# A change to a kernel

A Trainium2 kernel in Tile. Each change is traced through the code before it is run; then its result is given, and at the end why.

## The inputs

From the reference program:

~~~python
D_MODEL = 1024
BATCH = 1
SEQ = 2048
DEPTH = 1
DEC_BATCH = 1
DEC_SEQ = 1024
PAST_LEN = 128
CONV_WIDTH = 512
CONV_KERNEL = 31
N_HEADS = 4
HEAD_DIM = 64
V_DIM = 2 * HEAD_DIM
ATTN_WIDTH = N_HEADS * V_DIM
QK_WIDTH = N_HEADS * 2 * HEAD_DIM
ROPE_THETA = 10000.0
Q_BLOCK = 128
ALPHA = (2.0 * DEPTH) ** 0.25
BETA = (8.0 * DEPTH) ** -0.25
LN_EPS = 1e-5
SPLIT_SIZES = (CONV_WIDTH, CONV_WIDTH, CONV_WIDTH,
               QK_WIDTH, QK_WIDTH, ATTN_WIDTH,
               ATTN_WIDTH,
               D_MODEL, D_MODEL)
IN_WIDTH = sum(SPLIT_SIZES)
SPLIT_POINTS = tuple(int(v) for v in np.cumsum(SPLIT_SIZES)[:-1])
kernel_name = "hybrid_conformer_diffattn_encoder"
_first_inputs = setup_inputs
_narrow_inputs = setup_inputs
~~~

The reference program's inputs, by name, type and shape:

~~~text
x_prompt: float32 [1, 2048, 1024]
x_sample: float32 [1, 1024, 1024]
w_in: float32 [1, 1024, 5632]
b_in: float32 [1, 5632]
conv_dw: float32 [1, 31, 512]
conv_dw_b: float32 [1, 512]
conv_ln_g: float32 [1, 512]
conv_ln_b: float32 [1, 512]
w_conv_proj: float32 [1, 512, 1024]
b_conv_proj: float32 [1, 1024]
lam_q1: float32 [1, 64]
lam_k1: float32 [1, 64]
lam_q2: float32 [1, 64]
lam_k2: float32 [1, 64]
subln_g: float32 [1, 128]
w_attn_o: float32 [1, 512, 1024]
w_out: float32 [1, 1024, 1024]
b_out: float32 [1, 1024]
ln_g: float32 [1, 1024]
ln_b: float32 [1, 1024]
~~~

## The kernel

This version passes the check below. Parts that the changes do not touch are left out, as marked.

~~~python
import math
from collections import defaultdict
from contextlib import ExitStack
import numpy as np
import concourse.bass as bass
import concourse.tile as tile
from concourse import mybir
from concourse._compat import with_exitstack
F32 = mybir.dt.float32
F32R = mybir.dt.float32r
AF = mybir.ActivationFunctionType
ALU = mybir.AluOpType
PSUM = bass.MemoryType.PSUM
DRAM = bass.MemoryType.DRAM
P = 128
DM = 1024
KT = DM // P
CW = 512
CT = CW // P
TAPS = 31
HALO = (TAPS - 1) // 2
NH = 4
HD = 64
TB = 1024
LENS = (2048, 1024)
LAM_INIT = 0.8 - 0.6 * math.exp(-0.3 * 0)
ALPHA = 2.0 ** 0.25
EPS = 1e-5
SCALE = 1.0 / math.sqrt(HD)
KAPPA = 2.0 ** -11
LAGS = (8, 8)
NE = 8
CONV_N = TB + 16
NST = NH * sum(LENS) // P
ROOT_MAX = 1.8446742e19
GLU_A, GLU_B, CGATE, Q, K, V, AGATE, MCONV, MATTN = 0, 2, 4, 6, 8, 10, 12, 14, 18
@with_exitstack
def encoder_kernel(ctx: ExitStack, tc: tile.TileContext, t: dict):
    nc = tc.nc
    const = ctx.enter_context(tc.tile_pool(name="const", bufs=1))
    dram = ctx.enter_context(tc.tile_pool(name="dram", bufs=1, space=DRAM))
    cloads = []
    def cload(name, shape):
        cloads.append((const.tile(shape, F32, name=name), t[name]))
        return cloads[-1][0]
    bin_sb = cload("b_in_cols", [P, 44])
    dw_sb = cload("conv_dw", [P, CT, TAPS])
    cvec = cload("conv_vecs", [P, 3, CT])
# ... lines 49 to 51 left out
    ones_c = const.tile([P, P], F32R, name="ones_c")
    nc.vector.memset(ones_c.bitcast(F32), 1.0 / CW)
    ones1 = const.tile([P, 2], F32R, name="ones1")
    nc.vector.memset(ones1.bitcast(F32), 1.0)
    eps_t = const.tile([P, 1], F32, name="eps_t")
    nc.vector.memset(eps_t, EPS)
    zeros = const.tile([P, HALO], F32, name="zeros")
    nc.vector.memset(zeros, 0.0)
    qd, kd, vd, sd, sr, ud, cgd, agd, mcd, mad, ogd, ssqd, rrd = ([] for _ in range(13))
    for g, L in enumerate(LENS):
        qd.append([dram.tile([2, P, L], F32, name=f"qd{g}_{h}") for h in range(NH)])
        kd.append([dram.tile([2, P, L], F32, name=f"kd{g}_{h}") for h in range(NH)])
        vd.append(dram.tile([2, L // P, P, CW], F32, name=f"vd{g}"))
        sd.append([dram.tile([P, L], F32, name=f"sd{g}_{i}") for i in range(CT)])
        sr.append([dram.tile([P, L], F32, name=f"sr{g}_{i}") for i in range(CT)])
        ud.append([dram.tile([P, L + 2 * HALO], F32, name=f"ud{g}_{i}") for i in range(CT)])
        cgd.append([dram.tile([P, L], F32, name=f"cgd{g}_{i}") for i in range(CT)])
        agd.append([dram.tile([P, L], F32, name=f"agd{g}_{i}") for i in range(CT)])
        mcd.append([dram.tile([P, L], F32, name=f"mcd{g}_{i}") for i in range(KT)])
        mad.append([dram.tile([P, L], F32, name=f"mad{g}_{i}") for i in range(KT)])
        ssqd.append(dram.tile([NH * L // P, P], F32, name=f"ssqd{g}"))
        rrd.append(dram.tile([NH, L], F32, name=f"rrd{g}"))
        ogd.append([dram.tile([P, L], F32, name=f"ogd{g}_{i}") for i in range(NH)])
    def split(pool, tag, src, shape, bufs, lo_engine=None):
        hi = pool.tile(shape, F32R, name=tag + "h", bufs=bufs)
        lo = pool.tile(shape, F32R, name=tag + "l", bufs=bufs)
        nc.scalar.activation(hi, src, AF.Copy)
        (lo_engine or nc.vector).tensor_sub(lo, src, hi.bitcast(F32))
        return hi, lo
    def mm3(ps, a, b, first, last):
        (ah, al), (bh, bl) = a, b
        nc.tensor.matmul(ps, ah, bh, start=first, stop=False)
        nc.tensor.matmul(ps, al, bh, start=False, stop=False)
        nc.tensor.matmul(ps, ah, bl, start=False, stop=last)
    with ExitStack() as st:
        pool = lambda **k: st.enter_context(tc.tile_pool(reuse_waits="tile", **k))
# ... lines 88 to 91 left out
        cv = pool(name="a_cv", bufs=1)
# ... lines 93 to 95 left out
        tick, at = [0], defaultdict(list)
        def later(n, f):
            at[tick[0] + n].append(f)
        def begin_tick():
            for f in at.pop(tick[0], ()):
                f()
        def end_tick(taps):
            pump(taps)
            tick[0] += 1
        def load_raw(src, parts=1):
            raw = ld.tile([P, TB], F32, name="raw")
            for c in halves(parts):
                nc.sync.dma_start(raw[:, c], src[:, c] if parts > 1 else src)
            return raw
        def halves(parts):
            return [slice(i * TB // parts, (i + 1) * TB // parts) for i in range(parts)]
        def w_tiles():
            return [wp.tile([P, KT, 256], F32R, name=n) for n in ("wh", "wl")]
        def split_w(w, k0, k1, raw):
            hi, lo = (x[:, k0:k1] for x in w)
            raw = raw.rearrange("p (k f) -> p k f", f=256)
            nc.scalar.activation(hi, raw, AF.Copy)
            nc.gpsimd.tensor_sub(lo, raw, hi.bitcast(F32))
        class Weights:
            def __init__(self, c):
                self.raw = [load_raw(t["w_in"][c, :, i:i + 4]) for i in (0, 4)]
                self.w = None
            def split(self, i):
                if self.w is None:
                    self.w = w_tiles()
                split_w(self.w, 4 * i, 4 * i + 4, self.raw[i])
        def conv_unit(g, c, t0, t1):
            n = t1 - t0
            u = cv.tile([P, CONV_N + 2 * HALO], F32, name="uc", bufs=2)[:, :n + 2 * HALO]
            nc.sync.dma_start(u, ud[g][c][:, t0:t1 + 2 * HALO])
            acc = cv.tile([P, CONV_N], F32, name="acc", bufs=2)[:, :n]
            yield
            for k in range(TAPS):
                src = u[:, k:k + n]
                if k == 0:
                    nc.vector.tensor_scalar(acc, src, dw_sb[:, c, 0:1], cvec[:, 0, c:c + 1], op0=ALU.mult, op1=ALU.add)
                else:
                    nc.vector.scalar_tensor_tensor(acc, src, dw_sb[:, c, k:k + 1], acc, op0=ALU.mult, op1=ALU.add)
                yield
            nc.sync.dma_start(sr[g][c][:, t0:t1], acc)
        def norm(g, n):
            r = slice(n * 512, (n + 1) * 512)
            xs = [cv.tile([P, 512], F32, name="lx", bufs=CT) for _ in range(CT)]
            for c in range(CT):
                nc.sync.dma_start(xs[c], sr[g][c][:, r])
            tmp = lambda: cv.tile([P, 512], F32, name="lt", bufs=2)
            def sum4(parts):
                a, b = tmp(), tmp()
                nc.gpsimd.tensor_add(a, parts[0], parts[1])
                nc.gpsimd.tensor_add(b, parts[2], parts[3])
                nc.gpsimd.tensor_add(a, a, b)
                return split(cv, "lm", a, [P, 512], 1, nc.gpsimd)
            def mean(parts):
                m = psB.tile([P, 512], F32, name="psB")
                for i, part in enumerate(parts):
                    nc.tensor.matmul(m, ones_c, part, start=i == 0, stop=i == 1)
                return m
            yield 3
            parts = sum4(xs)
            yield 3
            m = mean(parts)
            yield 1
            sq = []
            for x in xs:
                nc.vector.tensor_sub(x, x, m)
                sq.append(cv.tile([P, 512], F32, name="lq", bufs=CT))
                nc.scalar.activation(sq[-1], x, AF.Square)
            yield 1
            parts = sum4(sq)
            yield 3
            m = mean(parts)
            yield 1
            rs = tmp()
            nc.scalar.activation(rs, m, AF.Sqrt, bias=eps_t)
            nc.vector.reciprocal(rs, rs)
            yield 1
            sg = [cv.tile([P, 512], F32, name="lq", bufs=CT) for _ in xs]
            for c, x in enumerate(xs):
                nc.vector.tensor_mul(x, x, rs)
                nc.scalar.activation(sg[c], x, AF.Sigmoid, bias=cvec[:, 2, c:c + 1], scale=cvec[:, 1, c:c + 1])
            yield 1
            for c, x in enumerate(xs):
                nc.vector.tensor_scalar(x, x, cvec[:, 1, c:c + 1], cvec[:, 2, c:c + 1], op0=ALU.mult, op1=ALU.add)
                nc.gpsimd.tensor_mul(x, x, sg[c])
                nc.sync.dma_start(sd[g][c][:, r], x)
            yield 2
        convs, norms = [], []
        def run_norms(it=None):
            if it is None:
                if not norms:
                    return
                it = norm(*norms.pop(0))
            n = next(it, None)
            if n is None:
                normer[0] = False
                start_norm()
            else:
                later(n, lambda: run_norms(it))
        normer = [False]
        def start_norm():
            if norms and not normer[0]:
                normer[0] = True
                later(1, run_norms)
        def pump(n):
            while n and convs:
                g, c, t0, t1, it = convs[0]
                if next(it, "end") == "end":
                    convs.pop(0)
                    if c == CT - 1:
                        done[g] = t1
                        while (normed[g] + 1) * 512 <= t1:
                            norms.append((g, normed[g]))
                            normed[g] += 1
                        start_norm()
                else:
                    n -= 1
        done, normed = [0, 0], [0, 0]
        order = [GLU_B, GLU_A, GLU_B + 1, GLU_A + 1, K, CGATE, K + 1, CGATE + 1, Q, AGATE, Q + 1, AGATE + 1, V, V + 1]
        order += list(range(MCONV, MCONV + 4)) + list(range(MATTN, MATTN + 4))
        def etile():
            return ev.tile([P, TB], F32, name="ev")
        class Block:
            def __init__(self, bi):
                self.bi, (self.g, self.b) = bi, blocks[bi]
                self.xs, self.glub = [], {}
                g, L, p0 = self.g, LENS[self.g], self.b * TB
                self.cos, self.sin = (cv.tile([P, TB], F32, name=n) for n in ("cos", "sin"))
                nc.sync.dma_start(self.cos, t["cos"][:, p0:p0 + TB])
                nc.sync.dma_start(self.sin, t["sin"][:, p0:p0 + TB])
                if self.b == 0:
                    for c in range(CT):
                        nc.sync.dma_start(ud[g][c][:, 0:HALO], zeros)
                        nc.sync.dma_start(ud[g][c][:, HALO + L:], zeros)
        def evac(B, c, j, ps):
            g, f, t0 = B.g, 2 * c + j, B.b * TB
            bias = bin_sb[:, f:f + 1]
            if c in (GLU_B, GLU_B + 1):
                B.glub[j] = s = etile()
                nc.scalar.activation(s, ps, AF.Sigmoid, bias=bias)
            elif c in (GLU_A, GLU_A + 1):
                s = B.glub[j]
                nc.vector.scalar_tensor_tensor(s, ps, bias, s, op0=ALU.add, op1=ALU.mult)
                nc.sync.dma_start(ud[g][2 * (c - GLU_A) + j][:, HALO + t0:HALO + t0 + TB], s)
            elif c in (CGATE, CGATE + 1, AGATE, AGATE + 1):
                s = etile()
                nc.scalar.activation(s, ps, AF.Sigmoid, bias=bias)
                nc.vector.scalar_tensor_tensor(s, ps, bias, s, op0=ALU.add, op1=ALU.mult)
                dst, i = (cgd, 2 * (c - CGATE) + j) if c < AGATE else (agd, 2 * (c - AGATE) + j)
                nc.sync.dma_start(dst[g][i][:, t0:t0 + TB], s)
            elif c >= MCONV:
                s = evm.tile([P, TB], F32, name="evm")
                nc.scalar.activation(s, ps, AF.Sigmoid, bias=bias)
                dst, i = (mcd, 2 * (c - MCONV) + j) if c < MATTN else (mad, 2 * (c - MATTN) + j)
                nc.sync.dma_start(dst[g][i][:, t0:t0 + TB], s)
            else:
                h = 2 * (c - (Q if c < K else K)) + j
                q, sw, qc = etile(), etile(), etile()
                nc.scalar.activation(q, ps, AF.Identity, bias=bias)
                nc.vector.scalar_tensor_tensor(qc, ps, bias, B.cos, op0=ALU.add, op1=ALU.mult)
                for a in range(4):
                    d = a ^ 1
                    nc.sync.dma_start(sw[d * 32:(d + 1) * 32], q[a * 32:(a + 1) * 32])
                def rotate():
                    nc.gpsimd.tensor_mul(sw, sw, B.sin)
                    nc.gpsimd.tensor_add(qc, qc, sw)
                def finish():
                    nc.scalar.activation(sw.bitcast(F32R), qc, AF.Copy)
                    nc.vector.tensor_sub(qc, qc, sw)
                    dst = qd if c < K else kd
                    nc.sync.dma_start(dst[g][h][0, :, t0:t0 + TB], sw)
                    nc.sync.dma_start(dst[g][h][1, :, t0:t0 + TB], qc)
                later(1, rotate)
                later(3, finish)
        def evac_v(B, c, t4, ps):
            o = (c - V) * 256
            vt, vh = etile(), etile()
            vt4, vh4 = (x.rearrange("p (t e) -> p t e", e=256) for x in (vt, vh))
            for i in range(4):
                nc.vector.tensor_add(vt4[:, i], ps[:, i * 256:(i + 1) * 256], bv[:, o:o + 256])
            def finish():
                nc.scalar.activation(vh.bitcast(F32R), vt, AF.Copy)
                nc.vector.tensor_sub(vt, vt, vh)
                for i, x in enumerate((vh4, vt4)):
                    r = B.b * 8 + t4 * 4
                    nc.sync.dma_start(vd[B.g][i, r:r + 4, :, o:o + 256].rearrange("t p e -> p t e"), x)
            later(1, finish)
        def load_x(raw, parts=1):
            hi = xp.tile([P, TB], F32R, name="xh")
            lo = xp.tile([P, TB], F32R, name="xl")
            for c in halves(parts):
                nc.scalar.activation(hi[:, c], raw[:, c], AF.Copy)
                nc.vector.tensor_sub(lo[:, c], raw[:, c], hi.bitcast(F32)[:, c])
            return hi, lo
        def mm(B, ps, w, j, k):
            for a, x in ((0, 0), (0, 1), (1, 0)):
                for n in range(2):
                    nc.tensor.matmul(ps[:, n * 512:(n + 1) * 512], w[a][:, k, j * P:(j + 1) * P],
                                     B.xs[k][x][:, n * 512:(n + 1) * 512],
                                     start=k == 0 and a == 0 and x == 0, stop=k == KT - 1 and a == 1)
        blocks = [(0, 0), (0, 1), (1, 0)]
        seq = [(bi, c) for bi in range(len(blocks)) for c in order]
        warm = cv.tile([P, 1], F32, name="warm")
        bv = cv.tile([P, CW], F32, name="bv")
        neglam, lscale, kscale, thr, epsl, gsub = (const.tile([P, 1], F32, name=n) for n in
                                                   ("neglam", "lscale", "kscale", "thr", "epsl", "gsub"))
        def lambdas():
            lprod = cv.tile([P, 2, HD], F32, name="lprod")
            nc.vector.tensor_mul(lprod, lamv[:, 0:4:2, :], lamv[:, 1:4:2, :])
            lsum = const.tile([P, 2], F32, name="lsum")
            nc.vector.reduce_sum(lsum, lprod, axis=mybir.AxisListType.X)
            nc.vector.tensor_scalar_min(lsum, lsum, 85.0)
            lexp = const.tile([P, 2], F32, name="lexp")
# ... lines 313 to 325 left out
            nc.vector.tensor_scalar_mul(gsub, subg, 1.0 - LAM_INIT)
        eng = mybir.EngineType
        with tc.manual_schedule(engines={eng.PE, eng.DVE, eng.Activation, eng.Pool}):
            nc.scalar.activation(warm, eps_t, AF.Sigmoid)
            ws, xs = [w_tiles()], []
            with tc.manual_schedule(engines={eng.SP}):
                for k in range(KT):
                    if k % 4 == 0:
                        raw = ld.tile([P, TB], F32, name="raw")
                    part = raw[:, k % 4 * 256:(k % 4 + 1) * 256]
                    nc.sync.dma_start(part, t["w_in"][order[0], :, k])
                    split_w(ws[0], k, k + 1, part)
                    parts = 1 if k else 2
                    xs.append(load_x(load_raw(t["xT"][0, :, k, :], parts), parts))
                nxt_w = Weights(order[1])
                B = Block(0)
# ... lines 342 to 344 left out
            lamv = cv.tile([P, 4, HD], F32, name="lam")
            nc.scalar.dma_start(lamv, bass.AP(tensor=t["lam"].tensor, offset=t["lam"].offset, ap=[[0, P], [HD, 4], [1, HD]]))
            nc.sync.dma_start(bv, bass.AP(tensor=t["b_v"].tensor, offset=t["b_v"].offset, ap=[[0, P], [1, CW]]))
            later(5, lambdas)
            for si, (bi, c) in enumerate(seq):
                w = ws.pop(0)
                last, first = c == order[-1], c == order[0]
                rate = (2, 2, 3)[bi]
                coming = nxt_w
                def prepare_w(i):
                    global_next = si + 2
                    if coming is not None:
                        coming.split(i)
                        if i == 1:
                            ws.append(coming.w)
                            return Weights(seq[global_next][1]) if global_next < len(seq) else None
                    return None
                made = [None]
                def step(i):
                    begin_tick()
                    if i < 2:
                        made[0] = prepare_w(i)
                if c in (V, V + 1):
                    for t4 in range(TB // P // 4):
                        ps = psA.tile([P, TB], F32, name="psA")
# ... lines 370 to 379 left out
                elif last or first:
                    nxt = []
                    raws = [load_raw(t["xT"][bi + 1, :, k, :]) for k in range(2)] if last and bi + 1 < len(blocks) else []
                    def next_x():
                        k = len(nxt)
                        nxt.append(load_x(raws[k]))
                        if k + 2 < KT:
                            raws.append(load_raw(t["xT"][bi + 1, :, k + 2, :]))
                    pss = [psA.tile([P, TB], F32, name="psA") for _ in range(2)]
                    for i in range(4):
                        step(i)
                        if raws:
                            for _ in range(1 if i == 0 else 2):
                                next_x()
                        for k in (2 * i, 2 * i + 1):
# ... lines 395 to 399 left out
                        end_tick(0 if raws else rate)
                    if raws:
                        next_x()
                        B = Block(bi + 1)
                        B.xs = nxt
                else:
                    for j in range(2):
                        ps = psA.tile([P, TB], F32, name="psA")
# ... lines 408 to 415 left out
                if c == GLU_A + 1:
                    t0, t1 = {(0, 0): (0, TB - 16), (0, 1): (TB - 16, 2 * TB), (1, 0): (0, TB)}[B.g, B.b]
                    convs += [(B.g, i, t0, t1, conv_unit(B.g, i, t0, t1)) for i in range(CT)]
            while at or convs or norms:
                begin_tick()
                end_tick(3)
    stats = const.tile([P, NST], F32, name="stats")
    col0 = [h * LENS[0] // P for h in range(NH)], [NH * LENS[0] // P + h * LENS[1] // P for h in range(NH)]
    def factors(g, pool, ps):
        n = NH * LENS[g] // P
        s0, s1, f = (pool.tile([NH * 16, P], F32, name=x, bufs=1)[:n] for x in ("ssq", "rs0", "fac"))
        nc.sync.dma_start(s0, ssqd[g])
        nc.tensor.transpose(ps[:n, :P], stats[:, col0[g][0]:col0[g][0] + n], ident)
        nc.vector.reciprocal(s1, ps[:n, :P])
        for _ in range(2):
            nc.vector.scalar_tensor_tensor(s0, s1, 1.0 / KAPPA, s0, op0=ALU.mult, op1=ALU.mult)
        nc.vector.tensor_scalar(f, s0, 1.0 / P, epsl[:n], op0=ALU.mult, op1=ALU.add)
        nc.vector.reciprocal(f, f)
        nc.vector.tensor_scalar(s0, s0, thr[:n], lscale[:n], op0=ALU.is_le, op1=ALU.mult)
        nc.vector.tensor_mul(s1, s1, s0)
        nc.scalar.activation(f, f, AF.Sqrt)
        nc.vector.tensor_mul(f, f, s1)
        nc.sync.dma_start(rrd[g].rearrange("h (t q) -> (h t) q", q=P), f)
    class Rows:
        def __init__(self, g, b):
            self.g, self.b, self.t0 = g, b, b * 512
            self.ins, self.gates, self.m, self.x, self.st = {"u": [], "o": []}, [], [], [], []
    def prepare(R, kind):
        g, r = R.g, slice(R.t0, R.t0 + 512)
        dst = R.ins[kind]
        loaded = []
        for i in range(CT + 2):
# ... lines 448 to 455 left out
            if i < CT:
# ... lines 457 to 459 left out
                loaded.append([cin.tile([P, 512], F32, name=n, bufs=2) for n in ("x1", "x2", "rb")[:len(src)]])
# ... lines 461 to 465 left out
    cw = ctx.enter_context(tc.tile_pool(name="c_w", bufs=1, reuse_waits="tile"))
    wres = {n: [cw.tile([P, CT, DM], F32R, name=n + x) for x in "hl"] for n in ("w_conv_proj", "w_attn_o")}
    with ExitStack() as st:
        pool = lambda **k: st.enter_context(tc.tile_pool(reuse_waits="tile", **k))
# ... lines 470 to 474 left out
        kvp = kv_stack.enter_context(tc.tile_pool(name="b_kv", bufs=2, side="right", reuse_waits="tile"))
# ... lines 476 to 478 left out
        class Head:
            def __init__(self, g, h):
                self.km, self.vv = {}, {}
                for hf in range(LENS[g] // 1024):
                    r = slice(hf * 1024, (hf + 1) * 1024)
                    for c in range(2):
                        self.km[c, hf] = kk = kvp.tile([P, 1024], F32R, name="km", bufs=6)
                        for i in range(2):
                            nc.sync.dma_start(kk.bitcast(F32)[i * HD:(i + 1) * HD], kd[g][h][i, c * HD:(c + 1) * HD, r])
                for hf in range(LENS[g] // 1024):
                    for i in range(2):
                        self.vv[hf, i] = vx = vp.tile([P, 8, P], F32R, name="vv")
                        nc.sync.dma_start(vx.bitcast(F32), vd[g][i, hf * 8:hf * 8 + 8, :, h * P:(h + 1) * P]
                                          .rearrange("t p e -> p t e"))
        class Pair:
            def __init__(self, g, h, qp):
                self.g, self.h, self.qp, self.L = g, h, qp, LENS[g]
                self.steps, self.lag = self.L // 256, LAGS[g]
                self.at, self.e, self.mx = 10 ** 6, {}, {}
                self.col = col0[g][h] + 2 * qp
            def load(self, head):
                self.km, self.vv = head.km, head.vv
                self.qt = []
                for c in range(2):
                    for i in range(2):
                        qq = kvp.tile([P, 256], F32R, name=f"qq{c}{i}", bufs=2)
                        for r in range(2):
                            nc.sync.dma_start(qq.bitcast(F32)[r * HD:(r + 1) * HD, :],
                                              qd[self.g][self.h][i, c * HD:(c + 1) * HD, self.qp * 256:self.qp * 256 + 256])
                        self.qt.append(qq)
        def score(p, j, c, hf):
            if hf == 0:
                if c == 0 or p.L == 2048:
                    p.tile = ep.tile([P, 2048], F32, name="e")
                p.e[j, c] = p.tile[:, c * p.L % 2048:][:, :p.L]
                p.mx[j, c] = sm.tile([P, 2], F32, name="mx")
            mx = p.mx[j, c]
            s = psS.tile([P, 1024], F32, name="s")
# ... lines 517 to 523 left out
        def soften(p, j, c):
            nh = p.L // 1024
            e = p.e[j, c]
            if c == 0:
                sc = stats[:, p.col + j:p.col + j + 1]
            else:
                sc = sm.tile([P, 1], F32, name="ssum")
            nc.scalar.activation(e, e, AF.Exp, bias=p.mx[j, c][:, nh - 1:nh], scale=-1.0, accum_out=sc)
            return sc
        def combine(p, j, sc):
            e, e0 = p.e[j, 1], p.e[j, 0]
            cc = sm.tile([P, 1], F32, name="cc")
            nc.vector.reciprocal(cc, sc)
            nc.gpsimd.tensor_mul(cc, cc, stats[:, p.col + j:p.col + j + 1])
            nc.gpsimd.tensor_scalar(e, e, cc, neglam, op0=ALU.mult, op1=ALU.mult)
            nc.gpsimd.tensor_add(e0, e0, e)
        def turn(p, kg):
            tp = psT.tile([P, 512], F32, name="tp").rearrange("p (a b) -> p a b", a=2)
            for i in range(2):
                for j in range(2):
                    kt = kg * 2 + i
                    nc.tensor.transpose(tp[:, i, j * P:(j + 1) * P], p.e[j, 0][:, kt * P:(kt + 1) * P], ident)
            ah = ap_.tile([P, 2, 256], F32R, name="ah")
            nc.scalar.activation(ah, tp, AF.Copy)
            return tp, ah
        def rest(tp, ah):
            al = ap_.tile([P, 2, 256], F32R, name="al")
            nc.vector.tensor_sub(al, tp, ah.bitcast(F32))
            return al
        def product(p, kg, ah, al):
            if kg == 0:
                p.ops = psO.tile([P, 512], F32, name="ops")
            for i in range(2):
                kt = kg * 2 + i
                mm3(p.ops[:, :256], (p.vv[kt // 8, 0][:, kt % 8], p.vv[kt // 8, 1][:, kt % 8]), (ah[:, i], al[:, i]), kt == 0, kt == p.L // P - 1)
        def squares(p):
            ot = sm.tile([P, 256], F32, name="ot", bufs=1)
            nc.scalar.activation(ot, p.ops[:, :256], AF.Copy)
            nc.sync.dma_start(ogd[p.g][p.h][:, p.qp * 256:p.qp * 256 + 256], ot)
            yield
            sq = sm.tile([P, 256], F32, name="sq", bufs=1)
            nc.scalar.activation(sq, ot, AF.Square, scale=kscale)
            yield
            p.sq = split(sm, "sq", sq, [P, 256], 1, nc.gpsimd)
            yield
        def sums(p, ps):
            row = sm.tile([1, 256], F32, name="row", bufs=1)
            for i in range(2):
                nc.tensor.matmul(ps.ops[0:1, 256:512], ones1[:, :1], p.sq[i], start=i == 0, stop=i == 1)
            nc.scalar.activation(row, ps.ops[0:1, 256:512], AF.Copy)
            c = p.col - col0[p.g][0]
            nc.sync.dma_start(ssqd[p.g][c:c + 2].rearrange("a b -> (a b)").unsqueeze(0), row)
            if p is pairs[NH * LENS[0] // 256 - 1]:
                late[now + 4].append(lambda: factors(0, sm, psT.tile([P, 512], F32, name="tp")))
        def resident():
            for n, (hi, lo) in wres.items():
                for k in range(CT):
                    for c in (slice(i, i + 256) for i in range(0, DM, 256)):
                        raw = sm.tile([P, 256], F32, name="wraw", bufs=1)
                        nc.sync.dma_start(raw, t[n][:, k, c])
                        yield
                        nc.scalar.activation(hi[:, k, c], raw, AF.Copy)
                        nc.gpsimd.tensor_sub(lo[:, k, c], raw, hi[:, k, c].bitcast(F32))
# ... lines 587 to 591 left out
        eng = mybir.EngineType
        with tc.manual_schedule(engines={eng.PE, eng.DVE, eng.Activation, eng.Pool}):
# ... lines 594 to 599 left out
            while todo or ready or before or mid or late:
# ... lines 601 to 617 left out
                        def f(p=p, j=j, c=c, now=now):
                            sc = soften(p, j, c)
                            if c == 1:
                                def f():
                                    combine(p, j, sc)
                                    live[0] -= p.L == 2048
                                late[now + 2].append(f)
# ... lines 625 to 653 left out
                if not todo and cin is None:
                    kv_stack.close()
                    cin = cin_stack.enter_context(tc.tile_pool(name="c_in", bufs=2, side="right", reuse_waits="tile"))
# ... lines 657 to 661 left out
    with ExitStack() as st:
        pool = lambda **k: st.enter_context(tc.tile_pool(reuse_waits="tile", **k))
# ... lines 664 to 668 left out
        def bload(name):
            s = bp.tile([P, DM], F32, name=name + "_b")
            nc.sync.dma_start(s, bass.AP(tensor=t[name].tensor, offset=t[name].offset, ap=[[0, P], [1, DM]]))
            return s
        def load_gates(R, f):
            r = slice(R.t0, R.t0 + 512)
            R.gates.append([io.tile([P, 512], F32, name=n, bufs=3) for n in ("mc", "ma")])
            for x, d in zip(R.gates[-1], (mcd, mad)):
                nc.sync.dma_start(x, d[R.g][f][:, r])
        def merge(R, meanwhile):
            for f in range(KT):
# ... lines 680 to 682 left out
                for n, src in (("w_conv_proj", R.ins["u"]), ("w_attn_o", R.ins["o"])):
                    y.append(psY.tile([P, 512], F32, name="y"))
# ... lines 685 to 695 left out
        def load_residual(R, tt):
            r0 = (0 if R.g == 0 else LENS[0]) + R.t0 + tt * P
            R.x.append(io.tile([P, DM], F32, name="xr", bufs=4))
            nc.sync.dma_start(R.x[tt], t["x"][r0:r0 + P, :])
        def residual(R, tt):
            nc.vector.scalar_tensor_tensor(R.x[tt], R.x[tt], ALPHA, bo, op0=ALU.mult, op1=ALU.add)
            R.st.append(io.tile([P, 2, 6], F32, name="bst", bufs=4))
        def finish(R, tt, parts=1):
            x, mv = R.x[tt], io.tile([P, 4], F32, name="mv", bufs=4)
            nc.vector.bn_aggr(mv[:, 0:2], R.st[tt])
            nc.vector.scalar_tensor_tensor(x, x, mv[:, 0:1], lg, op0=ALU.subtract, op1=ALU.mult)
            nc.scalar.activation(mv[:, 2:3], mv[:, 1:2], AF.Sqrt, bias=eps_t)
            nc.vector.reciprocal(mv[:, 3:4], mv[:, 2:3])
            for i in range(parts):
                c = slice(i * DM // parts, (i + 1) * DM // parts)
                nc.vector.scalar_tensor_tensor(x[:, c], x[:, c], mv[:, 3:4], lb[:, c], op0=ALU.mult, op1=ALU.add)
                nc.sync.dma_start(t["y"][R.g][R.t0 + tt * P:R.t0 + (tt + 1) * P, c], x[:, c])
        def add(R, n, tt, z):
            c = slice(n * 512, (n + 1) * 512)
            nc.vector.tensor_add(R.x[tt][:, c], R.x[tt][:, c], z)
            nc.vector.bn_stats(R.st[tt][:, n], R.x[tt][:, c])
        def w_piece(n, k, pool, tag, bufs, raw="zraw"):
            raw = cin.tile([P, 512], F32, name=raw, bufs=2)
            nc.sync.dma_start(raw, t["w_out"][:, k, n * 512:(n + 1) * 512])
            return split(pool, tag, raw, [P, 512], bufs, nc.gpsimd)
        order = [(n, k) for _ in rows for n in range(2) for k in range(KT)][:-KT]
        coming = []
        def next_piece():
            if order:
                coming.append(w_piece(*order.pop(0), io, "z", 3))
        def project(R, n, meanwhile):
            zs = [psZ.tile([P, 512], F32, name="z") for _ in range(4)]
            for k in range(KT):
                w = coming.pop(0)
                for tt in range(4):
                    mm3(zs[tt], [m[:, tt * P:(tt + 1) * P] for m in R.m[k]], w, k == 0, k == KT - 1)
                next_piece()
                for f in meanwhile[k:k + 1]:
                    f()
            for tt in range(4):
                add(R, n, tt, zs[tt])
        last = []
        def last_piece():
            k = len(last)
            last.append(w_piece(1, k, (cin, mp)[k // 4], "uo"[k // 4], 4, "x1"))
        def project_last(R):
            for tt in range(4):
                z = psZ.tile([P, 512], F32, name="z")
                for k in range(KT):
                    mm3(z, [m[:, tt * P:(tt + 1) * P] for m in R.m[k]], last[k], k == 0, k == KT - 1)
                add(R, 1, tt, z)
                finish(R, tt, 1 + tt // 3)
# ... lines 748 to 755 left out
        for R, nxt in zip(rows, rows[1:] + [None]):
            merge(R, meanwhile)
            if R is rows[0]:
                factors(1, io, psY.tile([P, 512], F32, name="y"))
# ... lines 760 to 770 left out
def _rope_tables():
    pos = np.arange(2048, dtype=np.float32)
    inv = (np.float32(1.0) / np.power(np.float32(10000.0), np.arange(0, HD, 2, dtype=np.float32) / np.float32(HD)))
    ang = (pos[None, :] * inv.astype(np.float32)[:, None]).astype(np.float32)
    c, s = np.cos(ang), np.sin(ang)
    cos = np.concatenate([c, c, c, c], axis=0)
    sin = np.concatenate([-s, s, -s, s], axis=0)
    return np.ascontiguousarray(cos, np.float32), np.ascontiguousarray(sin, np.float32)
def kernel(x_prompt, x_sample, w_in, b_in, conv_dw, conv_dw_b, conv_ln_g, conv_ln_b, w_conv_proj, b_conv_proj,
           lam_q1, lam_k1, lam_q2, lam_k2, subln_g, w_attn_o, w_out, b_out, ln_g, ln_b):
    import concourse.bacc as _bacc
    from concourse.bass_utils import run_bass_kernel_spmd as _run
    f = lambda a: np.ascontiguousarray(np.asarray(a))
    x = np.concatenate([f(x_prompt)[0], f(x_sample)[0]], axis=0)
    cos, sin = _rope_tables()
    cols = lambda v: v.reshape(-1, P).T
    host = {
        "xT": x.reshape(3, TB, KT, P).transpose(0, 3, 2, 1),
        "x": x,
        "w_in": f(w_in)[0].reshape(KT, P, 22, 256).transpose(2, 1, 0, 3),
        "b_in_cols": cols(f(b_in)[0]),
        "b_v": f(b_in)[0][2560:3072].reshape(1, CW),
        "conv_dw": f(conv_dw)[0].T.reshape(CT, P, TAPS).transpose(1, 0, 2),
        "conv_vecs": np.stack([cols(f(v)[0]) for v in (conv_dw_b, conv_ln_g, conv_ln_b)], axis=1),
        "w_conv_proj": f(w_conv_proj)[0].reshape(CT, P, DM).transpose(1, 0, 2),
        "b_conv_proj": cols(f(b_conv_proj)[0]),
        "lam": np.concatenate([f(lam_q1), f(lam_k1), f(lam_q2), f(lam_k2)], axis=0).reshape(1, 4, HD),
        "subln_g": f(subln_g)[0].reshape(P, 1),
        "w_attn_o": f(w_attn_o)[0].reshape(NH, P, DM).transpose(1, 0, 2),
        "w_out": f(w_out)[0].reshape(KT, P, DM).transpose(1, 0, 2),
        "b_out": f(b_out), "ln_g": f(ln_g), "ln_b": f(ln_b),
        "cos": cos, "sin": sin, "ident": np.eye(P, dtype=np.float32),
    }
    nc = _bacc.Bacc("TRN2", target_bir_lowering=False, num_devices=1, dynamic_dma_scratch_size=1024)
    arrays, t = {}, {}
    for name, a in host.items():
        a = np.ascontiguousarray(a)
        arrays["in_" + name] = a
        t[name] = nc.dram_tensor("in_" + name, a.shape, mybir.dt.from_np(a.dtype), kind="ExternalInput").ap()
    t["y"] = [nc.dram_tensor(f"out_{g}", (L, DM), F32, kind="ExternalOutput").ap() for g, L in enumerate(LENS)]
    with tile.TileContext(nc, schedule_with_timeline_sim=True) as tc:
        encoder_kernel(tc, t)
    r = _run(nc, [arrays], core_ids=[0])
    return tuple(r.results[0][f"out_{g}"].reshape(1, L, DM) for g, L in enumerate(LENS))
~~~

## The check

Each version is built for the chip and then run in the instruction-level simulator with its race detector on. The run must end, and the outputs must be finite and agree with the reference within bounds. A version can fail by a data race, a semaphore race, a deadlock, NaN or inf, wrong values, a read of memory that it has not written, or a refusal by the build. The simulator fills memory that was never written with NaN and refuses most reads of bytes that still belong to an earlier tile. Tile gives a tile its slot at its first write; tiles of one tag take their slots in the order in which the code first writes them, while other ready work may be reordered; a deadlock over slots is found when the kernel is built.

## Change 1, to the kernel above

~~~diff
--- before.py
+++ after.py
@@ -72,6 +72,7 @@
         ssqd.append(dram.tile([NH * L // P, P], F32, name=f"ssqd{g}"))
         rrd.append(dram.tile([NH, L], F32, name=f"rrd{g}"))
         ogd.append([dram.tile([P, L], F32, name=f"ogd{g}_{i}") for i in range(NH)])
+    wld = [dram.tile([P, KT, 256], F32, name=f"wld{c}") for c in range(22)]
     def split(pool, tag, src, shape, bufs, lo_engine=None):
         hi = pool.tile(shape, F32R, name=tag + "h", bufs=bufs)
         lo = pool.tile(shape, F32R, name=tag + "l", bufs=bufs)
@@ -111,33 +112,46 @@
             return [slice(i * TB // parts, (i + 1) * TB // parts) for i in range(parts)]
         def w_tiles():
             return [wp.tile([P, KT, 256], F32R, name=n) for n in ("wh", "wl")]
-        def split_w(w, k0, k1, raw):
+        def split_w(w, k0, k1, raw, low=True):
             hi, lo = (x[:, k0:k1] for x in w)
             raw = raw.rearrange("p (k f) -> p k f", f=256)
             nc.scalar.activation(hi, raw, AF.Copy)
-            nc.gpsimd.tensor_sub(lo, raw, hi.bitcast(F32))
+            if low:
+                nc.gpsimd.tensor_sub(lo, raw, hi.bitcast(F32))
         class Weights:
-            def __init__(self, c):
+            def __init__(self, c, kept):
+                self.c, self.kept = c, kept
                 self.raw = [load_raw(t["w_in"][c, :, i:i + 4]) for i in (0, 4)]
                 self.w = None
             def split(self, i):
                 if self.w is None:
                     self.w = w_tiles()
-                split_w(self.w, 4 * i, 4 * i + 4, self.raw[i])
-        def conv_unit(g, c, t0, t1):
-            n = t1 - t0
-            u = cv.tile([P, CONV_N + 2 * HALO], F32, name="uc", bufs=2)[:, :n + 2 * HALO]
-            nc.sync.dma_start(u, ud[g][c][:, t0:t1 + 2 * HALO])
-            acc = cv.tile([P, CONV_N], F32, name="acc", bufs=2)[:, :n]
-            yield
-            for k in range(TAPS):
-                src = u[:, k:k + n]
-                if k == 0:
-                    nc.vector.tensor_scalar(acc, src, dw_sb[:, c, 0:1], cvec[:, 0, c:c + 1], op0=ALU.mult, op1=ALU.add)
-                else:
-                    nc.vector.scalar_tensor_tensor(acc, src, dw_sb[:, c, k:k + 1], acc, op0=ALU.mult, op1=ALU.add)
-                yield
-            nc.sync.dma_start(sr[g][c][:, t0:t1], acc)
+                    if self.kept:
+                        nc.sync.dma_start(self.w[1].bitcast(F32), wld[self.c])
+                split_w(self.w, 4 * i, 4 * i + 4, self.raw[i], not self.kept)
+                if i == 1 and not self.kept:
+                    later(2, lambda: nc.sync.dma_start(wld[self.c], self.w[1].bitcast(F32)))
+        class Conv:
+            def __init__(self, g, c, t0, t1):
+                self.g, self.c, self.t0, self.t1, self.left, self.primed = g, c, t0, t1, TAPS, False
+                self.it = self.taps()
+            def prime(self):
+                self.primed = True
+                n = self.t1 - self.t0 + 2 * HALO
+                self.u = cv.tile([P, CONV_N + 2 * HALO], F32, name="uc", bufs=2)[:, :n]
+                nc.sync.dma_start(self.u, ud[self.g][self.c][:, self.t0:self.t0 + n])
+            def taps(self):
+                n, c = self.t1 - self.t0, self.c
+                self.acc = acc = cv.tile([P, CONV_N], F32, name="acc", bufs=2)[:, :n]
+                for k in range(TAPS):
+                    src = self.u[:, k:k + n]
+                    if k == 0:
+                        nc.vector.tensor_scalar(acc, src, dw_sb[:, c, 0:1], cvec[:, 0, c:c + 1], op0=ALU.mult, op1=ALU.add)
+                    else:
+                        nc.vector.scalar_tensor_tensor(acc, src, dw_sb[:, c, k:k + 1], acc, op0=ALU.mult, op1=ALU.add)
+                    yield
+            def store(self):
+                nc.sync.dma_start(sr[self.g][self.c][:, self.t0:self.t1], self.acc)
         def norm(g, n):
             r = slice(n * 512, (n + 1) * 512)
             xs = [cv.tile([P, 512], F32, name="lx", bufs=CT) for _ in range(CT)]
@@ -155,9 +169,9 @@
                 for i, part in enumerate(parts):
                     nc.tensor.matmul(m, ones_c, part, start=i == 0, stop=i == 1)
                 return m
-            yield 3
+            yield 2
             parts = sum4(xs)
-            yield 3
+            yield 2
             m = mean(parts)
             yield 1
             sq = []
@@ -167,7 +181,7 @@
                 nc.scalar.activation(sq[-1], x, AF.Square)
             yield 1
             parts = sum4(sq)
-            yield 3
+            yield 2
             m = mean(parts)
             yield 1
             rs = tmp()
@@ -182,7 +196,10 @@
             for c, x in enumerate(xs):
                 nc.vector.tensor_scalar(x, x, cvec[:, 1, c:c + 1], cvec[:, 2, c:c + 1], op0=ALU.mult, op1=ALU.add)
                 nc.gpsimd.tensor_mul(x, x, sg[c])
-                nc.sync.dma_start(sd[g][c][:, r], x)
+            def store():
+                for c, x in enumerate(xs):
+                    nc.sync.dma_start(sd[g][c][:, r], x)
+            later(2, store)
             yield 2
         convs, norms = [], []
         def run_norms(it=None):
@@ -201,22 +218,35 @@
             if norms and not normer[0]:
                 normer[0] = True
                 later(1, run_norms)
+        def finished(g, c, t1):
+            if c < CT - 1:
+                return
+            while (normed[g] + 1) * 512 <= t1:
+                norms.append((g, normed[g]))
+                normed[g] += 1
+            start_norm()
         def pump(n):
             while n and convs:
-                g, c, t0, t1, it = convs[0]
-                if next(it, "end") == "end":
+                u = convs[0]
+                if u.left == TAPS and not u.primed:
+                    u.prime()
+                    return
+                next(u.it)
+                u.left -= 1
+                n -= 1
+                if u.left == TAPS - 14 and len(convs) > 1:
+                    convs[1].prime()
+                if not u.left:
                     convs.pop(0)
-                    if c == CT - 1:
-                        done[g] = t1
-                        while (normed[g] + 1) * 512 <= t1:
-                            norms.append((g, normed[g]))
-                            normed[g] += 1
-                        start_norm()
-                else:
-                    n -= 1
-        done, normed = [0, 0], [0, 0]
-        order = [GLU_B, GLU_A, GLU_B + 1, GLU_A + 1, K, CGATE, K + 1, CGATE + 1, Q, AGATE, Q + 1, AGATE + 1, V, V + 1]
-        order += list(range(MCONV, MCONV + 4)) + list(range(MATTN, MATTN + 4))
+                    later(2, u.store)
+                    later(3, lambda u=u: finished(u.g, u.c, u.t1))
+        normed = [0, 0]
+        glu = [GLU_B, GLU_A, GLU_B + 1, GLU_A + 1]
+        others = [K, CGATE, K + 1, CGATE + 1, Q, AGATE, Q + 1, AGATE + 1, V, V + 1]
+        merges = [*range(MCONV, MCONV + 4), *range(MATTN, MATTN + 4)]
+        orders = [glu + others + merges] * 2 + [glu + merges + [K, CGATE, K + 1, CGATE + 1, Q, V, Q + 1, V + 1, AGATE, AGATE + 1]]
+        def taps_of(bi, c):
+            return 2 if bi == 0 or c in (K, K + 1, Q, Q + 1) else 4 if bi == 2 and c >= MCONV else 3
         def etile():
             return ev.tile([P, TB], F32, name="ev")
         class Block:
@@ -240,37 +270,38 @@
             elif c in (GLU_A, GLU_A + 1):
                 s = B.glub[j]
                 nc.vector.scalar_tensor_tensor(s, ps, bias, s, op0=ALU.add, op1=ALU.mult)
-                nc.sync.dma_start(ud[g][2 * (c - GLU_A) + j][:, HALO + t0:HALO + t0 + TB], s)
+                later(1, lambda: nc.sync.dma_start(ud[g][2 * (c - GLU_A) + j][:, HALO + t0:HALO + t0 + TB], s))
             elif c in (CGATE, CGATE + 1, AGATE, AGATE + 1):
                 s = etile()
                 nc.scalar.activation(s, ps, AF.Sigmoid, bias=bias)
                 nc.vector.scalar_tensor_tensor(s, ps, bias, s, op0=ALU.add, op1=ALU.mult)
                 dst, i = (cgd, 2 * (c - CGATE) + j) if c < AGATE else (agd, 2 * (c - AGATE) + j)
-                nc.sync.dma_start(dst[g][i][:, t0:t0 + TB], s)
+                later(1, lambda: nc.sync.dma_start(dst[g][i][:, t0:t0 + TB], s))
             elif c >= MCONV:
                 s = evm.tile([P, TB], F32, name="evm")
                 nc.scalar.activation(s, ps, AF.Sigmoid, bias=bias)
                 dst, i = (mcd, 2 * (c - MCONV) + j) if c < MATTN else (mad, 2 * (c - MATTN) + j)
-                nc.sync.dma_start(dst[g][i][:, t0:t0 + TB], s)
+                later(1, lambda: nc.sync.dma_start(dst[g][i][:, t0:t0 + TB], s))
             else:
                 h = 2 * (c - (Q if c < K else K)) + j
-                q, sw, qc = etile(), etile(), etile()
-                nc.scalar.activation(q, ps, AF.Identity, bias=bias)
+                sn, sw, qc = etile(), etile(), etile()
+                nc.vector.scalar_tensor_tensor(sn, ps, bias, B.sin, op0=ALU.add, op1=ALU.mult)
                 nc.vector.scalar_tensor_tensor(qc, ps, bias, B.cos, op0=ALU.add, op1=ALU.mult)
-                for a in range(4):
-                    d = a ^ 1
-                    nc.sync.dma_start(sw[d * 32:(d + 1) * 32], q[a * 32:(a + 1) * 32])
-                def rotate():
-                    nc.gpsimd.tensor_mul(sw, sw, B.sin)
-                    nc.gpsimd.tensor_add(qc, qc, sw)
+                def swap():
+                    for a in range(4):
+                        d = a ^ 1
+                        nc.sync.dma_start(sw[d * 32:(d + 1) * 32], sn[a * 32:(a + 1) * 32])
                 def finish():
                     nc.scalar.activation(sw.bitcast(F32R), qc, AF.Copy)
                     nc.vector.tensor_sub(qc, qc, sw)
+                def store():
                     dst = qd if c < K else kd
                     nc.sync.dma_start(dst[g][h][0, :, t0:t0 + TB], sw)
                     nc.sync.dma_start(dst[g][h][1, :, t0:t0 + TB], qc)
-                later(1, rotate)
+                later(1, swap)
+                later(2, lambda: nc.gpsimd.tensor_add(qc, qc, sw))
                 later(3, finish)
+                later(4, store)
         def evac_v(B, c, t4, ps):
             o = (c - V) * 256
             vt, vh = etile(), etile()
@@ -280,10 +311,12 @@
             def finish():
                 nc.scalar.activation(vh.bitcast(F32R), vt, AF.Copy)
                 nc.vector.tensor_sub(vt, vt, vh)
+            def store():
                 for i, x in enumerate((vh4, vt4)):
                     r = B.b * 8 + t4 * 4
                     nc.sync.dma_start(vd[B.g][i, r:r + 4, :, o:o + 256].rearrange("t p e -> p t e"), x)
             later(1, finish)
+            later(2, store)
         def load_x(raw, parts=1):
             hi = xp.tile([P, TB], F32R, name="xh")
             lo = xp.tile([P, TB], F32R, name="xl")
@@ -298,7 +331,7 @@
                                      B.xs[k][x][:, n * 512:(n + 1) * 512],
                                      start=k == 0 and a == 0 and x == 0, stop=k == KT - 1 and a == 1)
         blocks = [(0, 0), (0, 1), (1, 0)]
-        seq = [(bi, c) for bi in range(len(blocks)) for c in order]
+        seq = [(bi, c) for bi in range(len(blocks)) for c in orders[bi]]
         warm = cv.tile([P, 1], F32, name="warm")
         bv = cv.tile([P, CW], F32, name="bv")
         neglam, lscale, kscale, thr, epsl, gsub = (const.tile([P, 1], F32, name=n) for n in
@@ -325,7 +358,7 @@
             nc.vector.tensor_scalar_max(epsl, epsl, 1e-35)
             nc.vector.tensor_scalar_mul(gsub, subg, 1.0 - LAM_INIT)
         eng = mybir.EngineType
-        with tc.manual_schedule(engines={eng.PE, eng.DVE, eng.Activation, eng.Pool}):
+        with tc.manual_schedule(engines={eng.PE, eng.DVE, eng.Activation, eng.Pool, eng.SP}):
             nc.scalar.activation(warm, eps_t, AF.Sigmoid)
             ws, xs = [w_tiles()], []
             with tc.manual_schedule(engines={eng.SP}):
@@ -333,11 +366,11 @@
                     if k % 4 == 0:
                         raw = ld.tile([P, TB], F32, name="raw")
                     part = raw[:, k % 4 * 256:(k % 4 + 1) * 256]
-                    nc.sync.dma_start(part, t["w_in"][order[0], :, k])
+                    nc.sync.dma_start(part, t["w_in"][seq[0][1], :, k])
                     split_w(ws[0], k, k + 1, part)
                     parts = 1 if k else 2
                     xs.append(load_x(load_raw(t["xT"][0, :, k, :], parts), parts))
-                nxt_w = Weights(order[1])
+                nxt_w = Weights(seq[1][1], False)
                 B = Block(0)
                 B.xs = xs
             for x, src in cloads:
@@ -346,10 +379,16 @@
             nc.scalar.dma_start(lamv, bass.AP(tensor=t["lam"].tensor, offset=t["lam"].offset, ap=[[0, P], [HD, 4], [1, HD]]))
             nc.sync.dma_start(bv, bass.AP(tensor=t["b_v"].tensor, offset=t["b_v"].offset, ap=[[0, P], [1, CW]]))
             later(5, lambdas)
+            raws = []
+            def load_next_x():
+                raws.append(etile())
+                nc.sync.dma_start(raws[-1], t["xT"][bi + 1, :, len(raws) - 1, :])
             for si, (bi, c) in enumerate(seq):
                 w = ws.pop(0)
-                last, first = c == order[-1], c == order[0]
-                rate = (2, 2, 3)[bi]
+                pos = orders[bi].index(c)
+                left, first = len(orders[bi]) - 1 - pos if bi + 1 < len(blocks) else 99, pos == 0
+                last = left == 0
+                rate = taps_of(bi, c)
                 coming = nxt_w
                 def prepare_w(i):
                     global_next = si + 2
@@ -357,13 +396,15 @@
                         coming.split(i)
                         if i == 1:
                             ws.append(coming.w)
-                            return Weights(seq[global_next][1]) if global_next < len(seq) else None
+                            return Weights(seq[global_next][1], seq[global_next][0] > 0) if global_next < len(seq) else None
                     return None
                 made = [None]
                 def step(i):
                     begin_tick()
                     if i < 2:
                         made[0] = prepare_w(i)
+                    if left in (1, 2) and len(raws) < 7:
+                        load_next_x()
                 if c in (V, V + 1):
                     for t4 in range(TB // P // 4):
                         ps = psA.tile([P, TB], F32, name="psA")
@@ -379,16 +420,14 @@
                             end_tick(rate)
                 elif last or first:
                     nxt = []
-                    raws = [load_raw(t["xT"][bi + 1, :, k, :]) for k in range(2)] if last and bi + 1 < len(blocks) else []
                     def next_x():
-                        k = len(nxt)
-                        nxt.append(load_x(raws[k]))
-                        if k + 2 < KT:
-                            raws.append(load_raw(t["xT"][bi + 1, :, k + 2, :]))
+                        nxt.append(load_x(raws[len(nxt)]))
+                        if len(raws) < KT:
+                            load_next_x()
                     pss = [psA.tile([P, TB], F32, name="psA") for _ in range(2)]
                     for i in range(4):
                         step(i)
-                        if raws:
+                        if last:
                             for _ in range(1 if i == 0 else 2):
                                 next_x()
                         for k in (2 * i, 2 * i + 1):
@@ -397,9 +436,10 @@
                         if i == 3:
                             for j in range(2):
                                 later(1, lambda B=B, c=c, j=j, ps=pss[j]: evac(B, c, j, ps))
-                        end_tick(0 if raws else rate)
-                    if raws:
+                        end_tick(1 if last else rate)
+                    if last:
                         next_x()
+                        raws.clear()
                         B = Block(bi + 1)
                         B.xs = nxt
                 else:
@@ -413,12 +453,13 @@
                                 later(1, lambda B=B, c=c, j=j, ps=ps: evac(B, c, j, ps))
                             end_tick(rate)
                 nxt_w = made[0] if made[0] is not None else None
-                if c == GLU_A + 1:
+                if c in (GLU_A, GLU_A + 1):
                     t0, t1 = {(0, 0): (0, TB - 16), (0, 1): (TB - 16, 2 * TB), (1, 0): (0, TB)}[B.g, B.b]
-                    convs += [(B.g, i, t0, t1, conv_unit(B.g, i, t0, t1)) for i in range(CT)]
+                    units = [Conv(B.g, i, t0, t1) for i in ((0, 1) if c == GLU_A else (2, 3))]
+                    later(2, lambda units=units: convs.extend(units))
             while at or convs or norms:
                 begin_tick()
-                end_tick(3)
+                end_tick(4)
     stats = const.tile([P, NST], F32, name="stats")
     col0 = [h * LENS[0] // P for h in range(NH)], [NH * LENS[0] // P + h * LENS[1] // P for h in range(NH)]
     def factors(g, pool, ps):
@@ -774,7 +815,7 @@
     ang = (pos[None, :] * inv.astype(np.float32)[:, None]).astype(np.float32)
     c, s = np.cos(ang), np.sin(ang)
     cos = np.concatenate([c, c, c, c], axis=0)
-    sin = np.concatenate([-s, s, -s, s], axis=0)
+    sin = np.concatenate([s, -s, s, -s], axis=0)
     return np.ascontiguousarray(cos, np.float32), np.ascontiguousarray(sin, np.float32)
 def kernel(x_prompt, x_sample, w_in, b_in, conv_dw, conv_dw_b, conv_ln_g, conv_ln_b, w_conv_proj, b_conv_proj,
            lam_q1, lam_k1, lam_q2, lam_k2, subln_g, w_attn_o, w_out, b_out, ln_g, ln_b):
~~~

### Trace

1. The diff, hunk by hunk.
 - `wld`: 22 DRAM tiles `[P, KT, 256]`, one per weight chunk c.
 - `split_w` gains `low`. `Weights` gains `kept`: it reads `wld[c]` into `w[1]`, or stores `w[1]` there two ticks after its split.
 - `conv_unit` becomes `Conv` with `prime`, `taps`, `store` (tags `uc`, `acc`, 2 slots each).
 - `norm`: yields 3 become 2; the `sd` stores move two ticks later.
 - `pump`, `finished`, `orders`, `taps_of`: new pacing, and block 2 gets another chunk order.
 - `evac`: stores go through `later`; q/k multiply by sin before the swap (`sn`, tag `ev`). `evac_v`: store at tick +2.
 - `manual_schedule` gains `eng.SP`, so SP follows code order.
 - Startup: `seq[0][1]`, `Weights(seq[1][1], False)`. Loop: x loads come through `etile()`; `Weights(..., seq[global_next][0] > 0)`.
 - Conv units are queued in two pairs; the drain loop runs at 4 taps.
 - Host `sin` changes signs.

2. Rotation. Before, `sw[d] = q[a]` with `d = a ^ 1`, then times `sin[d]`, with quarters (-s, s, -s, s). Now `sn = (ps + bias) * sin` is formed at quarter a, then moved to d. For a = 0 the value lands in d = 1, whose old factor was s; the new table has s at quarter 0. For a = 1 it lands in d = 0, old factor -s; the new table has -s at quarter 1. Quarters 2 and 3 repeat this. The product is the same. `sn` is a VectorE instruction with one PSUM tensor (`ps`), one SBUF tensor (`B.sin`) and a `[P, 1]` scalar; the Trainium skill's PSUM page allows one PSUM tensor input, so the operand form is legal.

3. Ticks of a q/k evacuation at tick e: swap at e+1, add at e+2, finish at e+3, store at e+4. Each reads what the previous one wrote, and Tile sees those accesses in that order. The next evacuation comes at e+2 and another at e+4. At e+4 the store was registered at e, ahead of the evacuation registered at e+3, so the store is traced before the new `ev` tiles are written. The number of `ev` slots stands in left-out lines, so no exact slot sum is made.

4. Does a conv unit read `ud` before its store is traced? Chunk GLU_A ends with the tick counter at T. Its second evacuation runs at T, its store (`later(1, ...)`) at T+1, and `later(2, lambda units=units: convs.extend(units))` runs at T+2. `prime` happens in `pump` after that. Units 0 and 1 use `ud` tiles `2 * (c - GLU_A) + j` = 0 and 1, which chunk GLU_A writes; 2 and 3 come from GLU_A + 1. Ranges: block 0 reads columns 0 to 1037 and 0 to 1038 are written (15 zeros plus 1024). Block 1 reads 1008 to 2077, the end of the 2078-column tile, whose last 15 come from `zeros`. Block 2 reads 0 to 1053 of 1054. Each read follows its writes.

5. `pump` by hand: the first unit has left = 31 and is unprimed, so it is primed and `pump` returns. Later calls advance `u.it`; after 14 taps left is 17 = `TAPS - 14`, and `convs[1]` is primed if present. If absent, it is primed as head. Each unit passes 17 once, so none is primed twice. At left 0 the 31st `next` has met the 31st `yield`, without StopIteration. The third unit's `uc` load is traced when the second has done 14 taps, after the first's last read. `store` is at +2 and `finished` at +3, so norm n reads `sr` after its stores. Block 0's t1 = 1008 permits norm 0; block 1's 2048 permits norms 1 to 3; block 2 gives 0 and 1.

6. SP in code order: could a norm's `lx` load sit ahead of the store that frees its slot? `later(2, store)` is registered before the `yield 2` resumption, so the four stores are traced first, and the next norm begins one tick later. That cycle does not form.

7. x prefetch: in the last two chunks before a block's final one there are 4 + 4 steps, and `len(raws) < 7` stops at 7. The final chunk's step 0 consumes `raws[0]` and loads the eighth; 1 + 2 + 2 + 2 + 1 = 8 calls to `next_x`. `raws.clear()` follows. Indices agree. Preceding chunks are MATTN, which use `evm` and not `ev`; whether seven slots exist is in the left-out pool lines.

8. Who writes each `wld[c]` before its read? The only writer is `later(2, lambda: nc.sync.dma_start(wld[self.c], self.w[1].bitcast(F32)))`, inside `Weights.split` under `i == 1 and not self.kept`. The writers are therefore the `Weights` objects made with kept False:
 - `Weights(seq[1][1], False)`: c = GLU_A = 0 stores `wld[0]`.
 - si = 0 makes `Weights(seq[2][1], ...)`: c = GLU_B + 1 = 3, block 0, stores `wld[3]`.
 - A middle trip, si = 3: `seq[5]` is CGATE = 4, stores `wld[4]`.
 - si = 19: `seq[21]` = (0, MATTN + 3) = chunk 21, stores `wld[21]`.
 
 These cover seq positions 1 to 21. Position 0 is chunk GLU_B = 2.

9. Does any line store the low part of chunk 2? Its weights come from the startup loop: `split_w(ws[0], k, k + 1, part)` with `low=True`, on tiles from `ws, xs = [w_tiles()], []`. No `Weights` object is made for it, and that loop has no `wld` store. Lines left out of the kernel are unchanged and predate the name `wld`, so they cannot store to it.

10. Is chunk 2 read back? `orders[1]` begins with `glu`, so `seq[22]` = (1, GLU_B). At si = 20, `global_next` = 22 and `seq[22][0] > 0` is True, giving `Weights(2, True)`. At si = 21, `coming.split(0)` sees `self.w is None` and kept, and issues `nc.sync.dma_start(self.w[1].bitcast(F32), wld[2])`. `split_w` then runs with low False, so nothing overwrites `w[1]`. The DRAM tile `wld2` was never written on any schedule. Block 2 does the same at `seq[44]`. If the read were allowed, the NaN fill would enter the `a == 1` matmuls of GLU_B and go through the sigmoid into `ud`.

11. Chunk 21's store in block 0 precedes its block-1 read by about a block, so the other 21 tiles are sound.

12. Weighing: the read of `wld[2]` is certain and does not depend on schedule. A possible slot deadlock over `ev` with SP in order is only open, since the pool sizes are not printed. The forecast is a read of never-written memory, reported at the read itself before any NaN reaches an output.

Verdict before the run: it reads memory that it has not written, or goes out of bounds (chance of passing: 3 in 100).

### Result

The version produced NaN or inf.

~~~text
NonfiniteError: wld2_178 has 262144 nan elements, 100%
~~~

## Trying a fix

Steps 9 and 10 found it: the message's `wld2` is chunk GLU_B's tile, and its 262144 elements are 128 × 8 × 256, the whole tile. A repair can store the startup low part `ws[0][1]` once; steps 8 and 11 cover the other tiles.

~~~diff
--- before.py
+++ after.py
@@ -374,4 +374,5 @@
                 B = Block(0)
                 B.xs = xs
+                later(2, lambda lo=ws[0][1]: nc.sync.dma_start(wld[seq[0][1]], lo.bitcast(F32)))
             for x, src in cloads:
                 nc.scalar.dma_start(x, src)
~~~

The store is traced at tick 2, after all eight startup splits and before the third pair of weight tiles is written at tick 4, so it reads finished data and blocks no slot that it needs. Both later reads of `wld[2]` follow it. The added SP transfer waits on Pool work already traced. The remaining risk is a second fault that the NaN hid, in the rotation or the conv pacing; both read soundly. Chance of passing: 88 in 100.

The patched version passed the check.

The run confirms that one added store of `ws[0][1]` ends the failure, and that no second fault lay behind the NaN in this check; the patched version was not run on a chip. It cures the fault: both later reads of `wld[2]` now find the low part that the startup loop computed. The price is one more SP transfer; all of the change stays, and the printed lines show no other tile to mend.

## Why change 1 failed

A cached tile may be read back only after some store has filled it; here the only store stands under `not self.kept` in `Weights.split`, which the startup loop bypasses. Before the change each chunk's low part was recomputed by `tensor_sub` in `split_w`, in every block, so no read depended on an earlier store.

A chip (not run) would be harmed: `kept` skips the subtraction, so GLU_B in blocks 1 and 2 would multiply with whatever bytes that DRAM held.

The trace in hindsight. Steps 8 to 10 decided it: listing the writers of `wld` by seq position exposed the one position without a writer, and following `seq[22]` found its read. Step 12 and the verdict named the right fault under another class: the run reported it as NaN or inf, with the unwritten tile named in the message. Recounted, the 22 chunks per block, `seq[22]` and `seq[44]`, the 8 calls to `next_x` and the `ud` ranges hold. The steps per chunk outside the `last or first` branch, and the `ev` slot count, rested on left-out lines. The doubt over an `ev` slot deadlock is settled for this check: the patched version keeps those lines and passes.

To carry over. When a change caches a computed result for later iterations, list every place that produces such a result, including a separate startup path for the first item, and check that every entry that will be read back is filled by some store before its first read.
